# A change to a kernel

A Trainium2 kernel in raw Bass. Each change is traced through the code before it is run; then its result is given, and at the end why.

## The inputs

From the reference program:

~~~python
D_MODEL = 1024
BATCH = 1
SEQ = 512
DEPTH = 1
DEC_BATCH = 8
DEC_SEQ = 4
PAST_LEN = 4096
PAGE_SIZE = 128
HEAD_DIM = D_MODEL // 16
NSA_HEADS = 6
NSA_KV_HEADS = 2
NSA_GROUP = NSA_HEADS // NSA_KV_HEADS
NSA_WIDTH = NSA_HEADS * HEAD_DIM
NSA_KV_WIDTH = NSA_KV_HEADS * HEAD_DIM
CMP_BLOCK = 32
CMP_STRIDE = 16
CMP_HIDDEN = 2 * HEAD_DIM
SLC_BLOCK = 64
SLC_TOP = 8
NSA_WINDOW = 512
FORCE_SCORE = 1.0e4
DIL_PAIRS = ((128, 1), (512, 4), (2048, 16))
DIL_HEADS_PER_PAIR = 2
DIL_HEADS = DIL_HEADS_PER_PAIR * len(DIL_PAIRS)
DIL_WIDTH = DIL_HEADS * HEAD_DIM
POOL_WINDOWS = (2, 4, 8, 16)
POOL_WIDTH = D_MODEL // 4
POOL_GROUP_WIDTH = POOL_WIDTH // len(POOL_WINDOWS)
POOL_BUF = max(POOL_WINDOWS) - 1
MIX_WIDTH = NSA_WIDTH + DIL_WIDTH + POOL_WIDTH
IN_SPLITS = (NSA_WIDTH, 6 * NSA_KV_WIDTH, 3 * NSA_HEADS, 3 * DIL_WIDTH, POOL_WIDTH)
IN_COLS = sum(IN_SPLITS)
D_FF = 2816
Q_BLOCK = 128
NORM_EPS = 1e-6
SCALE = HEAD_DIM ** -0.5
~~~

The reference program's inputs, by name, type and shape:

~~~text
x_prompt: float32 [1, 512, 1024]
x_sample: float32 [8, 4, 1024]
cache_cmp_kv: float32 [1, 320, 128, 2, 2, 64]
cache_slc_kv: float32 [1, 320, 128, 2, 2, 64]
cache_win_kv: float32 [1, 8, 512, 2, 2, 64]
cache_dil0_kv: float32 [1, 8, 128, 2, 2, 64]
cache_dil1_kv: float32 [1, 8, 512, 2, 2, 64]
cache_dil2_kv: float32 [1, 8, 2048, 2, 2, 64]
state_pool: float32 [1, 8, 15, 256]
page_table: int32 [8, 32]
w_in: float32 [1, 1024, 2578]
w_out: float32 [1, 1024, 1024]
norm_gain: float32 [1, 3, 1024]
qk_gain: float32 [1, 6, 64]
ffn_in: float32 [1, 2, 1024, 5632]
ffn_out: float32 [1, 2, 2816, 1024]
cmp_w1: float32 [1, 2, 2048, 128]
cmp_b1: float32 [1, 2, 128]
cmp_w2: float32 [1, 2, 128, 64]
pool_w: float32 [1, 4, 64, 64]
pool_scale: float32 [1, 256]
~~~

## The kernel

This version passes the check below. Parts that the changes do not touch are left out, as marked.

~~~python
from contextlib import ExitStack
import numpy as np
import concourse.bass as bass
from concourse import mybir
F32 = mybir.dt.float32
F32R = mybir.dt.float32r
I32 = mybir.dt.int32
U32 = mybir.dt.uint32
ALU = mybir.AluOpType
ACT = mybir.ActivationFunctionType
AX = mybir.AxisListType
P = 128
D = 1024
KD = D // P
TP, NB, TS = 512, 8, 4
NS = NB * TS
T = TP + NS
HALF = T // 2
# ... lines 19 to 24 stand in the diff
BCH = FCH // 2
COLS = 2578
SLOT = BCH * P
RING = 4
# ... lines 29 to 46 left out
def const_layout():
    at, out = 0, {}
# ... lines 49 to 58 left out
CL, CN = const_layout()
def constants():
    c = np.zeros((P, CN), np.float32)
    def put(name, a):
        at, rows, n = CL[name]
        c[:rows, at:at + n] = a.reshape(rows, n)
# ... lines 65 to 84 left out
    last = np.zeros((P, 1))
# ... lines 86 to 97 left out
def sample_masks():
# ... lines 99 to 104 left out
    new = part("new").reshape(P, NB, 3, NB, TS)
    new[0:40] = NEG
    for t in range(TS):
        part("dil_old")[32 + t:40:TS, 256:256 + t] = NEG
        for b in range(NB):
            new[t:24:TS, b, 0, b, 0:t + 1] = 0.0
            new[32 + t:40:TS, b, 0, b, 0:t + 1] = 0.0
# ... lines 112 to 123 stand in the diff
        ctx.enter_context(nc.allow_non_contiguous_dma(reason="small transposed tables"))
        def sb(name, shape, dt=F32):
            return ctx.enter_context(nc.sbuf_tensor(name, shape, dt))
        def sem(name):
            return ctx.enter_context(nc.semaphore(name))
        FLOATS = dict(XT=KD * T, H=KD * T, BIG=5 * COLS, WR=2 * RING * SLOT, QTR=11 * TP, CKT=NB * 256, CV=NB * 2 * P,
                      VV=5 * 640, CO=CN, GB=4 * HALF)
        total = sum(8 * -(-n // 8) for n in FLOATS.values()) + 8
        sb("arena", [P, total])
        base = -(-(nc.sbuf_base - 4 * total) // 32) * 32
        place, at = {}, base
# ... lines 135 to 137 left out
        def put(name, shape, region, off=0, dt=F32):
            return nc.alloc_sbuf_tensor_at(name, shape, dt, offset=place[region] + 4 * off)
        XT = put("XT", [P, KD, T], "XT")
        HN = put("HN", [P, KD * T], "H")
        HNH = put("HNH", [P, KD, T], "H", dt=F32R)
        BIG = put("BIG", [P, 5 * COLS], "BIG")
        HIDH = put("HIDH", [P, BCH, T], "BIG", dt=F32R)
        HIDL = put("HIDL", [P, BCH, T], "BIG", BCH * T, dt=F32R)
        WR = put("WR", [P, 2 * RING * SLOT], "WR")
        WLO = put("WLO", [P, RING, SLOT], "WR", dt=F32R)
        WHI = put("WHI", [P, RING, SLOT], "WR", RING * SLOT, dt=F32R)
        QTR = put("QTR", [P, 11 * TP], "QTR")
        HNL = put("HNL", [P, KD, T], "QTR", dt=F32R)
        HNS = put("HNS", [P, KD, P], "QTR", KD * T, dt=F32R)
        CKT = put("CKT", [P, NB, 256], "CKT")
# ... lines 153 to 156 left out
        NG = sb("NG", [P, 3, KD])
        QG = sb("QG", [P, 6, HD])
        B1 = sb("B1", [P, 2])
        W2 = sb("W2", [P, 2, HD])
        PW = sb("PW", [P, 2, HD])
# ... lines 162 to 168 stand in the diff
        PTI = sb("PTI", [NPG, NB], I32)
        PTF = sb("PTF", [NPG, NB])
        GT = sb("GT", [P, 5, 18])
        SM = sb("SM", [P, 600])
        QA = sb("QA", [P, NB, 24])
        QD = sb("QD", [P, 3, NB, 8])
        QN = sb("QN", [P, 11, NS])
        GW = sb("GW", [P, NB, 3, 24])
        OP = sb("OP", [P, NB, 2, 24])
        SA = sb("SA", [P, 16])
        RT = sb("RT", [P, 5])
        PS = ctx.enter_context(nc.psum_tensor("PS", [P, 8, 512], F32))
        HNk = HN[:, :].rearrange("p (k t) -> p k t", k=KD)
        MIXT = HNk
# ... lines 183 to 188 left out
        def const(name):
            at, rows, n = CL[name]
            return CO[0:rows, at:at + n]
        ident, ones = const("ident"), const("ones")
        eps = const("eps")
        RB = GB[:, 0, :, :]
        SQ, SQA = GB[:, 0, :, :], GB[:, 1, :, :]
        RBf, SQAf = (t.rearrange("p h t -> p (h t)") for t in (RB, SQA))
        ld = {n: sem("ld_" + n) for n in ("const", "cw1", "small", "x", "page", "cw1b", "pieces")}
        d_ch = sem("dve_chain")
        g_rows = [sem("g_rows0"), sem("g_rows1")]
# ... lines 200 to 206 stand in the diff
        w_hi, w_lo, w_used = sem("w_hi"), sem("w_lo"), sem("w_used")
        rs = [{n: sem(f"rms{r}_{n}") for n in ("sq", "sum", "root", "f", "hi", "lo")} for r in range(3)]
        ff = [{n: sem(f"ffn{f}_{n}") for n in ("silu", "free", "mul", "hi", "lo")} for f in range(2)]
        pj_mm, pj_ev = sem("pj_mm"), sem("pj_ev")
        hn_ss, hn_rt, qn, p_ch = sem("hn_ss"), sem("hn_rt"), sem("qn"), sem("pool_chain")
        q_padded = sem("q_padded")
        qt_mm, qt_act, qt_dve = sem("qt_mm"), sem("qt_act"), sem("qt_dve")
        st_cmp, st_out = sem("st_cmp"), sem("st_out")
        pc = {n: sem("pc_" + n) for n in ("tr", "ev", "mm", "rows", "turn", "silu", "w", "ss", "rt", "n", "t", "ev2")}
        po = {n: sem("po_" + n) for n in ("st", "stev", "dl", "mm", "ev")}
        pa = {n: sem("pa_" + n) for n in ("s", "sev", "nb", "exp", "p", "t", "tev", "pv", "oev",
                                          "cs", "cnb", "cexp", "cp")}
        sc = {n: sem("sc_" + n) for n in ("gx", "gm", "s", "mx", "mt", "dg", "bc", "sub", "exp", "sum", "den",
                                          "im", "imt", "pv", "rows", "turn", "ix")}
        sa = {n: sem("sa_" + n) for n in ("pack", "pads", "turn", "copied", "ks", "nba", "expa", "ria", "nbb", "expb", "rib",
                                          "pva", "oea", "pvb", "oeb", "zero", "vn", "ex")}
        ld_kv = [[sem(f"ld_kv{u}_pair{g}") for g in range(4)] for u in range(2)]
        ld_mask = sem("ld_mask")
        ld_wd = [sem("ld_wd0"), sem("ld_wd1")]
        wo_ev = sem("wo_ev")
        mx = {n: sem("mix_" + n) for n in ("hi", "lo")}
        y_tr, y_ev, y_out = sem("y_tr"), sem("y_ev"), sem("y_out")
        cpy = sem("state_copies")
        pj_lo = sem("pj_low_rows")
        block = ctx.enter_context(nc.Block())
        XIN = [WR[:, 10240:11264], QTR[:, 4608:5632], VV[:, :, :].rearrange("p a b -> p (a b)")[:, 2176:3200],
# ... lines 233 to 243 stand in the diff
        CW1L = [put("CW1L0", [P, 16, P], "WR", 8192, dt=F32R), put("CW1L1", [P, 16, P], "CKT", dt=F32R)]
# ... lines 245 to 251 stand in the diff
        SQT = GB[:, :, :, :].rearrange("p a b c -> p (a b c)")
        CW1B = WR[:, 0:4096].rearrange("p (v c e) -> p v c e", v=2, c=16)
        PCS = HN[0:32, 0:4096]
        o = 8192
        UT = WR[:, o:o + 1056].rearrange("p (c t) -> p c t", c=2)
        UTS = WR[:, o + 1056:o + 1360].rearrange("p (c b t) -> p c b t", c=2, b=NB)
        PTC = WR[:, o + 1360:o + 2384].rearrange("p (v s n) -> p v s n", v=2, s=8)
        HRW = WR[0:63, 4096 + 3208:4096 + 3464]
        HIDP = WR[:, o + 2384:o + 2512].rearrange("p (q n) -> p q n", q=4)
        PST = WR[0:120, o + 2512:o + 2768]
# ... lines 262 to 273 left out
        SB = BIG[:, 0:4608].rearrange("p (u b n) -> p u b n", u=3, b=3)
        PTS = BIG[:, 4608:6144].rearrange("p (u n) -> p u n", u=3)
        SC = BIG[:, 12032:12800].rearrange("p (h n) -> p h n", h=6)
        SS = SM[:, 0:110].rearrange("p (t n) -> p t n", t=5)
# ... lines 278 to 280 left out
        MX, DEN, WT, NBI = (SM[:, 144 + 9 * n:153 + 9 * n].rearrange("p (u n) -> p u n", u=3) for n in range(4))
# ... lines 282 to 306 left out
        KV = [WR[:, 0:TS * KVT], BIG[:, 0:TS * KVT]]
# ... lines 308 to 315 left out
        KPK = [GBf[0:SEL7, 512 * n:512 * (n + 1)].rearrange("p (j c) -> p j c", j=4) for n in range(2)]
        DEC = put("DEC", [P, 9280], "QTR")
        QX = DEC[:, 0:18 * P]
# ... lines 319 to 323 left out
        OEA, OEB, VN, ETD = DEC[:, 6592:6720], DEC[:, 7104:7488], DEC[:, 7616:8128], DEC[:, 8128:9280]
# ... lines 325 to 328 left out
        MXA, NBA, SUA, RIA = (SA[:, n:n + 1] for n in range(4))
# ... lines 330 to 335 left out
        IMT = CS[:, 1538:1666].rearrange("p (c r) -> p c r", c=2)
        IM = CS[0:64, 1666:1922]
        SCR, M8 = CS[0:64, 1922:1986], CS[0:64, 1986:1994]
        GX = CS[0:NS, 1994:2570].rearrange("p (c n) -> p c n", c=3)
# ... lines 340 to 366 left out
        def windows(V, link, u, a, b_, dl, n0, n, head):
            src, dst = u, a
            for step, w in enumerate((2, 4, 8, 16)):
# ... lines 370 to 383 left out
                if head:
                    link(V.tensor_tensor(d, dst[r, c][..., m:n], pw.to_broadcast([HD, n - m]), ALU.mult))
                    ins = V.tensor_tensor(d, d, u[r, c][..., m:n], ALU.subtract)
                else:
                    ins = V.scalar_tensor_tensor(d, dst[r, c][..., m:n], pw, u[r, c][..., m:n], ALU.mult, ALU.subtract)
                if step < 3:
                    link(ins)
                src, dst = dst, (b_ if dst is a else a)
            return ins
# ... lines 393 to 410 stand in the diff
                    sl = (first + gs) % RING
                    if used is not None:
                        sp.wait_ge(w_used, used + gs)
                    dst = RAW[:, sl, 0:KD * P].rearrange("p (k n) -> p k n", k=KD)
                    sp.dma_start(dst, src[:, :, bass.ds(c * P + gs * FF, P)]).then_inc(landed[sl], 16)
            def ffn_loads(f):
                for blk in range(2):
# ... lines 418 to 435 left out
                    src = I["ffn_out"][0, f].rearrange("(k p) n -> p k n", p=P)[:, blk * BCH:(blk + 1) * BCH, :]
                    for oc in range(KD):
                        sl = (L + oc) % RING
                        sp.wait_ge(w_used, L + oc - RING + 1)
                        sp.dma_start(RAW[:, sl, :].rearrange("p (k n) -> p k n", k=BCH),
                                     src[:, :, oc * P:(oc + 1) * P]).then_inc(landed[sl], 16)
# ... lines 442 to 458 left out
            sp.dma_start(PST, I["state_pool"][0].rearrange("b t c -> (b t) c")).then_inc(ld["pieces"], 16)
# ... lines 460 to 482 left out
            for dst, src in states():
                sp.dma_start(dst, src).then_inc(st_out, 16)
                n_states += 1
            assert n_states == N_STATES
            def load_wd(b):
# ... lines 488 to 490 left out
                sp.dma_start(KDL0[x], I["cache_dil0_kv"][0, b].rearrange("p x h d -> p (x h d)")).then_inc(ld_wd[x], 16)
# ... lines 492 to 495 left out
                kv = KV[x][SEL7:SEL7 + TS, :].rearrange("p (t n) -> p t n", t=TS)
                new = O["slc_s"][0, b].rearrange("t x h d -> t (x h d)").unsqueeze(1).to_broadcast([TS, TS, 256])
                for h in range(2):
                    sp.dma_start(kv[:, :, h * 1024 + 768:h * 1024 + 1024], new).then_inc(ld_wd[x], 16)
# ... lines 500 to 507 left out
            sp.dma_start(MASK, I["consts"][:, CN:CN + MASK_COLS]).then_inc(ld_mask, 16)
# ... lines 509 to 522 left out
            for tt in range(5):
                R = tile_rows(tt)
                sp.wait_ge(y_ev, 2 * (tt + 1))
                dst = O["y_p"][0, tt * P:(tt + 1) * P, :] if tt < 4 else O["y_s"].rearrange("b t n -> (b t) n")
                sp.dma_start(dst, YO[0:R, tt, :]).then_inc(y_out, 16)
            sp.wait_ge(y_out, 16 * 5)
            sp.wait_ge(st_out, 16 * n_states)
# ... lines 530 to 546 stand in the diff
            for name, src, w in (("dil2_s", "cache_dil2_kv", 2048), ("dil1_s", "cache_dil1_kv", 512),
                                 ("win_s", "cache_win_kv", 512), ("dil0_s", "cache_dil0_kv", 128)):
                for b in range(NB):
                    pieces.append((O[name][0, b].rearrange("t x h d -> t (x h d)")[0:w - TS, :],
                                   I[src][0, b].rearrange("t x h d -> t (x h d)")[TS:w, :], copied))
                    copied += w - TS
            pieces.append((O["pool_s"][0][:, 0:15 - TS], I["state_pool"][0][:, TS:15], copied))
            assert len(pieces) == N_COPIES
            for dst, src, before in pieces:
                pool.wait_ge(w_used, 4 + 66 * before // copied)
                pool.dma_start(dst, src).then_inc(cpy, 16)
            n_link = [0]
            def link(ins):
                n_link[0] += 1
                ins.then_inc(p_ch, 1)
                pool.wait_ge(p_ch, n_link[0])
# ... lines 563 to 602 left out
            for b in range(2, NB):
                pool.wait_ge(sa["pva"], b - 1)
                load_slc(b)
        @block.tensor
# ... lines 607 to 613 stand in the diff
                if i == 0:
                    pe.wait_ge(ld["x"], 80)
                else:
                    pe.wait_ge(x_ev, i)
                if X_AT(i) >= 7:
                    pe.wait_ge(w_copied, (X_AT(i) + 1) // 4 - 1)
                bank = x_bank(i)
                if i < KD:
                    for t in range(4):
                        mm = pe.transpose(PS[:, bank, t * P:(t + 1) * P], XIN[t][:, i * P:(i + 1) * P], ident)
                else:
                    for k in range(KD):
                        mm = pe.transpose(PS[:, bank, k * NS:(k + 1) * NS], XIN[4][0:NS, k * P:(k + 1) * P],
                                          ident[0:NS, 0:NS])
                mm.then_inc(x_tr, 1)
            def rms(r):
                if r == 0:
                    pe.wait_ge(ld["const"], 16)
                pe.wait_ge(rs[r]["sq"], 1)
                for hf in range(2):
# ... lines 634 to 654 stand in the diff
                    pe.wait_ge(silu_done, n - 1)
                out = PS[:, 4 + n % 2, :].rearrange("p (h m) -> p h m", h=2)
                for x in range(4):
                    j, c = x // 2, x % 2
                    w = 8 * c + 2 * q + j
                    hi, lo = CW1H[:, kv, w, :], CW1L[kv][:, w, :]
                    pe.matmul(out, hi, pt[:, 0, j, :, c:c + 256], start=(q == 0 and x == 0), stop=False)
                    pe.matmul(out, hi, pt[:, 1, j, :, c:c + 256], start=False, stop=False)
                    mm = pe.matmul(out, lo, pt[:, 0, j, :, c:c + 256], start=False, stop=(q == 3 and x == 3))
                    if x == 3:
                        mm.then_inc(m_done, 1)
                    if x in after:
                        after[x]()
            def x_sums():
                pe.wait_ge(ld["const"], 16)
# ... lines 670 to 674 left out
            def second(n):
                kv = n % 2
                if n == 0:
                    pe.wait_ge(ld["small"], SMALL)
# ... lines 679 to 683 left out
                turned = sum(X_AT(i) + 1 < 4 * n + 4 for i in range(KD + 1))
                if turned:
                    pe.wait_ge(x_ev, turned)
                for ct in range(2):
                    for h in range(2):
                        c = (ct * 2 + h) * HD
# ... lines 690 to 702 stand in the diff
                    after[2] = lambda X=X: second(X // 4 - 1)
                for i in range(KD + 1):
                    if X == X_AT(i):
                        after[0] = lambda i=i: turn_x(i)
                hidden(X, after)
            second(2 * NB - 1)
            pe.wait_ge(w_copied, 2 * NB)
            def three(out, a, b, first, last):
# ... lines 711 to 819 left out
            for m in range(ITEMS):
# ... lines 821 to 823 left out
                for tt in range(5):
                    R = tile_rows(tt)
                    src = QP[0:R, tt, m, :, :].rearrange("p h d -> p (h d)") if m < 3 else \
# ... lines 827 to 832 left out
            pe.wait_ge(ld["pieces"], 32)
# ... lines 834 to 865 left out
            def importance():
                pe.wait_ge(sc["im"], 1)
                for ct in range(2):
                    mm = pe.transpose(PS[0:64, 5, ct * P:(ct + 1) * P], IMT[:, ct, :], ident)
                mm.then_inc(sc["imt"], 1)
                for b in range(NB):
                    for ct in range(2):
                        mm = pe.matmul(PS[:, 6, b * 24:(b + 1) * 24], CV[:, b, ct, :], ECM[:, ct, b * 24:(b + 1) * 24],
# ... lines 874 to 880 stand in the diff
                    for s in range(8):
                        mm = pe.matmul(PS[0:63, 2, kv * P:(kv + 1) * P], PTC[:, kv, s, c:c + 63],
                                       CW1B[:, kv, 8 * c + s, :], start=(c == 0 and s == 0), stop=(c == 1 and s == 7))
                if kv == 0:
# ... lines 885 to 888 left out
            for kv in range(2):
# ... lines 890 to 908 left out
            pe.transpose(PS[0:SEL7, 7, 0:64], ROWS.rearrange("p s r -> p (s r)"), ident[0:64, 0:64]).then_inc(sc["turn"], 1)
            pe.wait_ge(pc["n"], 1)
            pe.transpose(PS[:, 2, 0:31], CKP, ident[0:31, 0:31]).then_inc(pc["t"], 1)
# ... lines 912 to 915 left out
            def scores(u):
# ... lines 917 to 928 left out
                for x, b in enumerate(U["br"]):
                    B = U["s0"] + x
# ... lines 931 to 936 left out
            def turn(u, x):
                U = units[u]
                B = 3 * u + x
# ... lines 940 to 949 left out
            def values(u, x):
                U = units[u]
                B = 3 * u + x
# ... lines 953 to 991 left out
                turns(("T", b, x), tiles, w)
# ... lines 993 to 1018 left out
            def slc_values(b):
# ... lines 1020 to 1023 left out
                kv = KV[b % 2].rearrange("p (t h n) -> p t h n", t=TS, h=2)
                for t in range(TS):
                    for j in range(4):
                        R = SEL7 if j < 3 else SEL7 + TS
# ... lines 1028 to 1030 left out
            def wd_values(b):
# ... lines 1032 to 1037 left out
                at = lambda t, j: t[:, j * 256 + P:(j + 1) * 256]
# ... lines 1039 to 1113 left out
            for tt in range(5):
                R = tile_rows(tt)
# ... lines 1116 to 1123 left out
        def _(act):
            act.dma_start(NG[:, :, :], I["norm_gain"][0].rearrange("r (k p) -> p r k", p=P)).then_inc(ld["small"], 16)
            act.dma_start(QG[:, :, :].rearrange("p a d -> p (a d)"),
                          I["qk_gain"].rearrange("l a d -> l (a d)").to_broadcast([P, 6 * HD])).then_inc(ld["small"], 16)
            act.dma_start(PT8[:, :], I["page_table"]).then_inc(ld["small"], 16)
            act.dma_start(B1[:, :], I["cmp_b1"][0].rearrange("v e -> e v")).then_inc(ld["small"], 16)
            act.dma_start(W2[:, :, :], I["cmp_w2"][0].rearrange("v e d -> e v d")).then_inc(ld["small"], 16)
            for q in range(2):
                act.dma_start(PW[q * HD:(q + 1) * HD, :, :],
                              I["pool_w"][0].rearrange("(c q) i e -> q i c e", q=2)[q]).then_inc(ld["small"], 16)
            act.dma_start(PSC[:, :], I["pool_scale"][0].rearrange("(c p) -> p c", p=P)).then_inc(ld["small"], 16)
            def lead(L, n, it=0, step=0, shift=0):
# ... lines 1136 to 1150 stand in the diff
                    act.wait_ge(ld["small"], SMALL)
                if n:
                    act.wait_ge(w_done, n)
                act.activation(HIDC[:, :, 0:255], PS[:, 4 + n % 2, :].rearrange("p (h m) -> p h m", h=2)[:, :, 0:255], ACT.Silu,
                               bias=B1[:, n % 2:n % 2 + 1]).then_inc(silu_done, 1)
            def rms(r):
                if r == 0:
                    act.wait_ge(ld["const"], 16)
# ... lines 1159 to 1181 stand in the diff
                    act.wait_ge(ld["const"], 16)
                    act.wait_ge(rs[0]["sum"], 1)
                    act.activation(RBf[:, 0:TP], PS[:, 7, :], ACT.Sqrt, bias=eps, scale=1.0 / D)
                    act.activation(RBf[:, TP:T], PS[:, 6, TP // 2:TP // 2 + NS], ACT.Sqrt, bias=eps, scale=1.0 / D)\
                        .then_inc(rs[0]["root"], 1)
            def parts(r):
                for hf in range(2):
                    t = slice(hf * HALF, (hf + 1) * HALF)
                    for k in range(KD):
                        act.wait_ge(rs[r]["f"], hf * KD + k + 1)
                        act.activation(HNH[:, k, t], HNF[:, k, t], ACT.Copy).then_inc(rs[r]["hi"], 1)
            def ffn(f, after):
                for blk in range(2):
                    L0 = L_FFN[f] + blk * L_BLOCK
                    e0 = blk * (BCH + KD)
                    def chunk(m, it, step, nxt):
# ... lines 1198 to 1206 left out
                        act.activation(HIDH[:, row, :], HIDF[:, row, :], ACT.Copy).then_inc(ff[f]["hi"], 1)
# ... lines 1208 to 1212 left out
                    for oc in range(KD):
# ... lines 1214 to 1222 left out
                        if f == 0 and blk == 1:
                            act.wait_ge(rs[1]["f"], oc + 1)
                            act.activation(HNH[:, oc, 0:TP], HNF[:, oc, 0:TP], ACT.Copy)
                            act.activation(HNS[:, oc, 0:NS], HNF[:, oc, TP:T], ACT.Copy).then_inc(rs[1]["hi"], 1)
# ... lines 1227 to 1265 left out
            for kv in range(2):
                act.wait_ge(pc["tr"], kv + 1)
                for h in range(2):
                    for s in range(2):
                        src = PS[h * HD:(h + 1) * HD, kv, :].rearrange("p (s u n) -> p s u n", s=8, u=2)[:, :, s, :]
                        last = act.activation(PTC[s * HD:(s + 1) * HD, kv, :, h * 32:(h + 1) * 32], src, ACT.Copy)
# ... lines 1272 to 1288 left out
            def exps(u):
# ... lines 1290 to 1295 left out
                for x, b in enumerate(U["br"]):
                    n = (i + 1 - b["j0"]) * P
                    y = x if U["nsa"] else 0
                    last = act.activation(SB[:, u % 3, x, 0:n], SB[:, u % 3, x, 0:n], ACT.Exp,
                                          bias=NBI[:, u % 3, y:y + 1], scale=SCALE, accum_out=DEN[:, u % 3, x:x + 1])
                last.then_inc(pa["exp"], 1)
            def tevac(u):
                U = units[u]
                for x in range(3):
                    B = 3 * u + x
# ... lines 1306 to 1342 left out
            for b in range(NB + 1):
# ... lines 1344 to 1377 left out
                if b < NB:
                    name = ("EA", b)
                    R = SEL7 + TS
# ... lines 1381 to 1387 left out
                    for t in range(TS):
                        r = slice(32 * t, 32 * t + 6)
                        last = act.activation(OEA[r, :], PS[r, 6, t * P:(t + 1) * P], ACT.Copy, scale=RIA[r, :])
                    last.then_inc(sa["oea"], 1)
# ... lines 1392 to 1396 left out
            for k in range(KD):
                act.activation(MIXH[:, k, :], MIXT[:, k, :], ACT.Copy).then_inc(mx["hi"], 1)
# ... lines 1399 to 1403 left out
            for x in range(1, 10, 2):
                R = tile_rows(x // 2)
                act.wait_ge(y_tr, x + 1)
                act.wait_ge(y_ev, x)
                act.activation(YO[0:R, x // 2, 512:1024], PS[0:R, x % 4, :], ACT.Copy).then_inc(y_ev, 1)
        @block.vector
        def _(dve):
            n_link = [0]
            def link(ins):
                n_link[0] += 1
                ins.then_inc(d_ch, 1)
                dve.wait_ge(d_ch, n_link[0])
            V = nc.vector
# ... lines 1417 to 1432 stand in the diff
                    link(V.tensor_tensor(SQA, x, x, ALU.mult))
                    return
                link(V.tensor_tensor(SQ, x, x, ALU.mult))
                ins = V.tensor_tensor(SQA, SQA, SQ, ALU.add)
                if k < KD - 1:
                    link(ins)
                else:
                    ins.then_inc(rs[r]["sq"], 1)
            def inverse(n):
                dve.wait_ge(rs[0]["root"], 1)
                t = RBf[:, n * (T // 4):(n + 1) * (T // 4)]
                ins = V.reciprocal(t, t)
                if n == 3:
                    link(ins)
            def remain(L, n, it=0, step=0):
                sl = L % RING
# ... lines 1449 to 1461 stand in the diff
                dst = CV[:, n // 2, :, :] if n % 2 else CKb[:, n // 2, :, :]
                V.tensor_copy(dst, PS[:, 6 + n % 2, 0:256].rearrange("p (c n) -> p c n", c=2)).then_inc(w_copied, 1)
            def cw_lo(v):
# ... lines 1465 to 1486 stand in the diff
                    inverse(X + 7 - NCH)
                if X == NCH - 1:
                    remain(0, KD * P)
# ... lines 1490 to 1503 left out
            def hn(r):
# ... lines 1505 to 1508 left out
                for hf in range(2):
# ... lines 1510 to 1512 left out
                    for k in range(KD + 1):
# ... lines 1514 to 1516 left out
                        if k:
                            dve.wait_ge(rs[r]["hi"], hf * KD + k)
                            V.tensor_tensor(HNL[:, k - 1, t], HNF[:, k - 1, t], HNH[:, k - 1, t].bitcast(F32),
                                            ALU.subtract).then_inc(rs[r]["lo"], 1)
# ... lines 1521 to 1576 left out
            for n in range(4):
                last = V.tensor_copy(CKT[:, 2 * n:2 * n + 2, :],
# ... lines 1579 to 1590 left out
            def squares_of(n):
# ... lines 1592 to 1596 left out
                for R, ts in ((P, (0, 2)), (P, (2, 4)), (NS, (4, 5))):
# ... lines 1598 to 1601 left out
                    ins = V.tensor_reduce(SS[0:R, ts[0]:ts[1], off:off + nh], q.rearrange("p (t n d) -> p t n d", t=nt, d=HD),
# ... lines 1603 to 1607 left out
            def scale_by(n):
                c, nh, g, off = SECTIONS[n]
                dve.wait_ge(hn_rt, n + 1)
                for R, ts, nt in ((P, slice(0, 4), 4), (NS, slice(4, 5), 1)):
# ... lines 1612 to 1616 left out
                    if n == 0:
                        for h in range(2):
                            ins = V.tensor_tensor(QP[0:R, ts, :, h, :], x[:, :, 3 * h:3 * h + 3, :],
                                                  gain.to_broadcast([R, nt, 3, HD]), ALU.mult)
                    else:
                        ins = V.tensor_tensor(x, x, gain.to_broadcast([R, nt, nh, HD]), ALU.mult)
# ... lines 1623 to 1637 left out
            for m in range(ITEMS):
                dve.wait_ge(qt_mm, m + 1)
                dst = QN[:, m, :] if m < IT_U else UTS[:, m - IT_U, :, 15:19]
                src = PS[:, 2 * (m % 4) + 1, 0:NS]
                if m >= IT_U:
                    src = src.rearrange("p (b t) -> p b t", b=NB)
# ... lines 1644 to 1647 left out
            for h in range(2):
                r = slice(h * HD, (h + 1) * HD)
                for g in range(3):
                    V.tensor_copy(QA[r, :, (h * 3 + g) * TS:(h * 3 + g + 1) * TS],
                                  QN[r, g, :].rearrange("p (b t) -> p b t", b=NB))
                    ins = V.tensor_copy(QD[r, g, :, h * TS:(h + 1) * TS],
# ... lines 1654 to 1658 left out
            for c in range(3):
                ins = V.tensor_tensor(GX[:, c, :].rearrange("p (b h t) -> p b h t", b=NB, h=6), own,
# ... lines 1661 to 1663 left out
            for c in range(2):
                last = V.tensor_copy(UTS[:, c, :, 0:15], PS[:, 4, c * P:c * P + 120].rearrange("p (b t) -> p b t", b=NB))
# ... lines 1666 to 1696 left out
            for ct in range(2):
                ins = V.tensor_reduce(IMT[:, ct, :].rearrange("p (n t) -> p n t", t=TS),
# ... lines 1699 to 1751 left out
            def lift(u):
# ... lines 1753 to 1758 left out
                for x, b in enumerate(U["br"]):
                    B = U["s0"] + x
# ... lines 1761 to 1763 left out
                    if n:
                        src, dst = PS[:, B % 3, 0:n * P], s[:, 0:n * P]
# ... lines 1766 to 1778 left out
                else:
                    for x, b in enumerate(U["br"]):
                        ins = V.tensor_reduce(MX[:, u % 3, x:x + 1], SB[:, u % 3, x, 0:(i + 1 - b["j0"]) * P], AX.X,
# ... lines 1782 to 1823 left out
            def pack(b, t):
# ... lines 1825 to 1828 left out
                for h in range(2):
                    u = t * KVT + h * 1024
                    src = KV[b % 2][0:SEL7, u:u + 1024].rearrange("p (j c) -> p j c", j=4)
                    ins = V.tensor_copy(KPK[t % 2][:, :, h * HD:(h + 1) * HD], src[:, :, h * HD:(h + 1) * HD])
# ... lines 1833 to 1840 left out
            def pads(b):
# ... lines 1842 to 1848 left out
                for g in (1, 2):
                    at = (5 + 4 * g) * P + 32
                    ins = V.tensor_copy(diagonal(QX[:, at:at + 4 * (P + 1)]),
# ... lines 1852 to 1898 left out
            for h in range(2):
                r = slice(h * HD, (h + 1) * HD)
                for g in range(3):
                    ins = V.tensor_copy(MIXT[r, 3 + g, TP:T].rearrange("p (b t) -> p b t", b=NB),
# ... lines 1903 to 1919 left out
            for x in range(0, 10, 2):
                R = tile_rows(x // 2)
# ... lines 1922 to 1939 left out
def kernel(**inputs):
# ... lines 1941 to 1943 left out
    arrays, ins, outs = {}, {}, {}
# ... lines 1945 to 1948 left out
    for name, a in given.items():
        arrays[f"in_{name}"] = a
        ins[name] = nc.dram_tensor(f"in_{name}", a.shape, mybir.dt.from_np(a.dtype), kind="ExternalInput").ap()
    for name, shape in _OUTS:
        outs[name] = nc.dram_tensor(f"out_{name}", shape, F32, kind="ExternalOutput").ap()
# ... lines 1954 to 1956 left out
~~~

## The check

Each version is built for the chip and then run in the instruction-level simulator with its race detector on. The run must end, and the outputs must be finite and agree with the reference within bounds. A version can fail by a data race, a semaphore race, a deadlock, NaN or inf, wrong values, a read of memory that it has not written, or a refusal by the build. The simulator fills memory that was never written with NaN and refuses most reads of bytes that still belong to an earlier tile. The race detector takes semaphore waits and drains, with what follows from them, as order. Queue order serves between TensorE's matmuls and transposes, except in the row-tile case below; on another engine it does not order a compute instruction's write after an earlier compute instruction's read, whatever the distance. It also counts as data races, when nothing orders them, two engines on one PSUM bank and 32-partition quadrant, reads included; two matmuls from different row tiles of one tiling mode into one bank and quadrant; and two Pool instructions in which different Q7 cores both read or both write the same 16 partitions, the cores being counted from each operand's start partition. A wait on an engine's compute instruction covers its earlier compute instructions. Most reads of SBUF or PSUM bytes last written under another tensor's name are refused, padding included.

## Change 1, to the kernel above

~~~diff
--- before.py
+++ after.py
@@ -19,6 +19,7 @@
 QT_TILES = TP // P
 PAGE, PAST = 128, 4096
 NPG = PAST // PAGE
+NPIECE = NPG // 4
 HD = 64
 FF = 2816
 FCH = FF // P
@@ -112,12 +113,13 @@
             new[32 + t:40:TS, b, 1:3, b, t] = 0.0
     return m
 def row_in_page():
-    return (np.arange(P) % 8).astype(np.float32)[:, None]
+    p = np.arange(P)
+    return (p % 8 * 4 + p // 32).astype(np.float32)[:, None]
 def page_selectors():
-    s = np.zeros((NPG, 2, P), np.float32)
-    for half in range(2):
-        s[half * 16 + np.arange(P) // 8, half, np.arange(P)] = 1.0
-    return s.reshape(NPG, 2 * P)
+    s = np.zeros((NPG, NPIECE, P), np.float32)
+    for g in range(NPIECE):
+        s[4 * g + np.arange(P) % 32 // 8, g, np.arange(P)] = 1.0
+    return s.reshape(NPG, NPIECE * P)
 def build(nc, I, O):
     ctx = ExitStack()
     with ctx:
@@ -162,7 +164,7 @@
         PSC = sb("PSC", [P, 2])
         RIP = sb("RIP", [P, 1])
         I8 = sb("I8", [64, 8], U32)
-        IXC = sb("IXC", [P, 2, NB], U32)
+        IXC = sb("IXC", [P, NPIECE, NB], U32)
         IXS = sb("IXS", [SEL7, 64], U32)
         PT8 = sb("PT8", [NB, NPG], I32)
         PT8F = sb("PT8F", [NB, NPG])
@@ -200,7 +202,7 @@
         ix = sem("page_index_steps")
         cw_parts = sem("cw1_parts")
         x_tr, x_ev = sem("x_tr"), sem("x_ev")
-        t_done, ev_act, ev_dve = sem("t_done"), sem("ev_act"), sem("ev_dve")
+        pt_turned, pt_hi, pt_lo = sem("pt_turned"), sem("pt_hi"), sem("pt_lo")
         m_done, silu_done, w_done, w_copied = sem("m_done"), sem("silu_done"), sem("w_done"), sem("w_copied")
         ck_ss, ck_n, ck_t = sem("ck_ss"), sem("ck_root_then_normal"), sem("ck_turned_then_copied")
         landed = [sem(f"ring{s}_landed") for s in range(RING)]
@@ -233,11 +235,13 @@
                CV[:, 4:8, :, :].rearrange("p b c n -> p (b c n)"), GB[:, :, :, :].rearrange("p a b c -> p (a b c)")[:, 0:D]]
         X_AT = lambda i: 5 + 2 * i
         x_bank = lambda i: 6 + (X_AT(i) + 1) // 4 % 2
-        PB = [t[:, 0:8192].rearrange("p (h n) -> p h n", h=2) for t in (WR, BIG)]
+        PB = [t[:, 0:8192].rearrange("p (g n) -> p g n", g=NPIECE) for t in (WR, BIG)]
         YO = BIG[:, 0:5 * D].rearrange("p (t n) -> p t n", t=5)
         PCW = 258
         CHUNK = 2 * 2 * 2 * PCW
         PTX = [put(f"PT{n}", [P, 2, 2, 2, PCW], r, at + n % 2 * CHUNK, dt=F32R)
+               for n, (r, at) in enumerate((("BIG", 8192), ("BIG", 8192), ("H", 0), ("H", 0)))]
+        PTR = [put(f"PR{n}", [P, 2, 2, 2, PCW], r, at + n % 2 * CHUNK)
                for n, (r, at) in enumerate((("BIG", 8192), ("BIG", 8192), ("H", 0), ("H", 0)))]
         HIDC = BIG[:, 12320:12832].rearrange("p (u n) -> p u n", u=2)
         CW1H = put("CW1H", [P, 2, 16, P], "QTR", dt=F32R)
@@ -245,7 +249,7 @@
         NCH = 8 * NB
         CW1 = [t.rearrange("p (c e) -> p c e", c=16)
                for t in (HN[:, 0:2048], CKT[:, :, :].rearrange("p b n -> p (b n)"))]
-        SELP = QTR[0:NPG, 4096:4096 + 2 * P].rearrange("p (s m) -> p s m", s=2)
+        SELP = QTR[0:NPG, 4096:4096 + NPIECE * P].rearrange("p (s m) -> p s m", s=NPIECE)
         CK = VV[:, :, :].rearrange("p a b -> p (a b)")[:, 0:2048]
         CKS = CKT[:, :, :].rearrange("p b n -> p (b n)")
         QP = VV[:, :, :].rearrange("p a b -> p (a b)")[:, 0:5 * 384].rearrange("p (t g h d) -> p t g h d", t=5, g=3, h=2)
@@ -393,18 +397,22 @@
         @block.sync
         def _(sp):
             sp.dma_start(PTI[:, :], I["page_table"].rearrange("b n -> n b")).then_inc(ld["page"], 16)
-            sp.dma_start(SELP, I["selp"].rearrange("p (s m) -> p s m", s=2)).then_inc(ld["page"], 16)
+            sp.dma_start(SELP, I["selp"].rearrange("p (s m) -> p s m", s=NPIECE)).then_inc(ld["page"], 16)
             sp.dma_start(RIP[:, :], I["rip"]).then_inc(ld["page"], 16)
             sp.dma_start(ident, I["consts"][:, 0:P]).then_inc(ld["page"], 16)
-            w1 = I["cmp_w1"][0].rearrange("v (c p) e -> v p c e", p=P)
-            sp.dma_start(CW1[0], w1[0]).then_inc(ld["cw1"], 16)
-            sp.wait_ge(g_rows[0], 32)
-            sp.dma_start(CW1[1], w1[1]).then_inc(ld["cw1b"], 16)
+            w1 = I["cmp_w1"][0].rearrange("v (c a w d) e -> v c a d w e", c=2, a=4, w=8)
+            def cw_loads(v, landing):
+                for c in range(2):
+                    for a in range(4):
+                        sp.dma_start(CW1[v][32 * a:32 * a + 32, 8 * c:8 * c + 8, :], w1[v, c, a]).then_inc(landing, 16)
+            cw_loads(0, ld["cw1"])
+            sp.wait_ge(g_rows[0], 16 * NPIECE)
+            cw_loads(1, ld["cw1b"])
             for t in range(4):
                 sp.dma_start(XIN[t], I["x_prompt"][0, t * P:(t + 1) * P, :]).then_inc(ld["x"], 16)
             sp.dma_start(XIN[4][0:NS, :], I["x_sample"].rearrange("b t n -> (b t) n")).then_inc(ld["x"], 16)
             sp.dma_start(CO[:, P:CN], I["consts"][:, P:CN]).then_inc(ld["const"], 16)
-            sp.wait_ge(t_done, 16 * (NB - 1))
+            sp.wait_ge(pt_turned, 8 * (NB - 1))
             def chunk_loads(f, first, c, used):
                 src = I["ffn_in"][0, f].rearrange("(k p) n -> p k n", p=P)
                 for gs in range(2):
@@ -530,17 +538,17 @@
             sp.wait_ge(cpy, 16 * N_COPIES)
         @block.gpsimd
         def _(pool):
-            cmp_rows = I["cache_cmp_kv"][0].rearrange("n (r s) x h d -> (n r) (s x h d)", s=16)
+            cmp_rows = I["cache_cmp_kv"][0].rearrange("n (r s) x h d -> (n r) (s x h d)", s=4)
             slc_rows = I["cache_slc_kv"][0].rearrange("n (r s) x h d -> (n r) (s x h d)", s=4)
             pool.wait_ge(ix, 3)
             for b in range(NB):
                 if b == 1:
-                    pool.wait_ge(g_rows[0], 32)
+                    pool.wait_ge(g_rows[0], 16 * NPIECE)
                 if b >= 2:
-                    pool.wait_ge(t_done, 16 * (b - 1))
-                for half in range(2):
-                    pool.indirect_dma_start(PB[b % 2][:, half, :], None, cmp_rows,
-                                            bass.IndirectOffsetOnAxis(ap=IXC[:, half, b:b + 1], axis=0))\
+                    pool.wait_ge(pt_turned, 8 * (b - 1))
+                for g in range(NPIECE):
+                    pool.indirect_dma_start(PB[b % 2][:, g, :], None, cmp_rows,
+                                            bass.IndirectOffsetOnAxis(ap=IXC[:, g, b:b + 1], axis=0))\
                         .then_inc(g_rows[b % 2], 16)
             pieces = []
             copied = 0
@@ -607,7 +615,7 @@
         def _(pe):
             pe.wait_ge(ld["page"], 64)
             pe.wait_ge(ix, 1)
-            for s in range(2):
+            for s in range(NPIECE):
                 mm = pe.matmul(PS[:, 7, s * NB:(s + 1) * NB], SELP[:, s, :], PTF[:, :], start=True, stop=True)
             mm.then_inc(ix, 1)
             def turn_x(i):
@@ -634,21 +642,9 @@
                     mm = pe.matmul(PS[:, hf, 0:HALF], ones, SQA[:, hf, :], start=True, stop=True)
                 mm.then_inc(rs[r]["sum"], 1)
             pe.wait_ge(ix, 3)
-            def turn_pieces(X, p):
-                b, kv, q = X // 8, X // 4 % 2, X % 4
-                if X % 8 == 0 and p == 0:
-                    pe.wait_ge(g_rows[b % 2], 32 * (b // 2 + 1))
-                if X >= 2:
-                    pe.wait_ge(ev_dve, 2 * (X - 2) + p + 1)
-                for j in range(2):
-                    c = (4 * q + 2 * j + p) * 256 + kv * P
-                    for half in range(2):
-                        mm = pe.transpose(PS[:, 2 * (X % 2) + p, j * 256 + half * P:j * 256 + (half + 1) * P],
-                                          PB[b % 2][:, half, c:c + P], ident)
-                mm.then_inc(t_done, 1)
             def hidden(X, after):
                 n, kv, q, pt = X // 4, X // 4 % 2, X % 4, PTX[X % 4]
-                pe.wait_ge(ev_dve, 2 * (X + 1))
+                pe.wait_ge(pt_lo, X + 1)
                 if X in (0, 4):
                     pe.wait_ge(cw_parts, 2 + X // 2)
                 if q == 0 and n >= 2:
@@ -690,13 +686,8 @@
                         mm = pe.matmul(PS[:, 6 + n % 2, c:c + HD], HIDC[:, h, ct * P:(ct + 1) * P], W2[:, kv, :],
                                        start=True, stop=True)
                 mm.then_inc(w_done, 1)
-            for X in range(2):
-                for p in range(2):
-                    turn_pieces(X, p)
             for X in range(NCH):
                 after = {}
-                if X + 2 < NCH:
-                    after = {2 * p + 1: (lambda X=X, p=p: turn_pieces(X + 2, p)) for p in range(2)}
                 if X == NCH - 10:
                     after[0] = x_sums
                 if X >= 4 and X % 4 == 0:
@@ -874,7 +865,7 @@
                                        start=(ct == 0), stop=(ct == 1))
                 mm.then_inc(sc["pv"], 1)
             rows_max()
-            pe.wait_ge(ld["cw1b"], 32)
+            pe.wait_ge(ld["cw1b"], 144)
             pe.wait_ge(pc["ev"], 2)
             for kv in range(2):
                 for c in range(2):
@@ -1136,15 +1127,16 @@
                 sl = L % RING
                 act.wait_ge(landed[sl], it * (4 * step) + 16 * (L // RING + 1))
                 act.activation(WHI[:, sl, 0:n], RAW[:, sl, 0:n], ACT.Copy).then_inc(w_hi, 1)
-            def evac_hi(X, p):
-                act.wait_ge(t_done, 2 * X + p + 1)
-                if X >= 4:
-                    act.wait_ge(m_done, X - 3)
-                for h in range(2):
-                    last = act.activation(PTX[X % 4][p * HD:(p + 1) * HD, 0, :, h, 0:256],
-                                          PS[h * HD:(h + 1) * HD, 2 * (X % 2) + p, :].rearrange("p (j n) -> p j n", j=2),
-                                          ACT.Copy)
-                last.then_inc(ev_act, 1)
+            def pieces_hi(X):
+                act.wait_ge(pt_turned, X + 1)
+                act.activation(PTX[X % 4][:, 0, :, :, 0:256], PTR[X % 4][:, 1, :, :, 0:256], ACT.Copy).then_inc(pt_hi, 1)
+            def x_copied(i):
+                act.wait_ge(x_tr, i + 1)
+                if i < KD:
+                    act.activation(XT[:, i, 0:TP], PS[:, x_bank(i), :], ACT.Copy).then_inc(x_ev, 1)
+                else:
+                    act.activation(XT[:, :, TP:T], PS[:, x_bank(i), 0:KD * NS].rearrange("p (k t) -> p k t", k=KD), ACT.Copy)\
+                        .then_inc(x_ev, 1)
             def silu(n):
                 act.wait_ge(m_done, 4 * (n + 1))
                 if n == 0:
@@ -1159,23 +1151,24 @@
                 act.wait_ge(rs[r]["sum"], 1)
                 act.activation(RB, PS[:, 0:2, 0:HALF], ACT.Sqrt, bias=eps, scale=1.0 / D).then_inc(rs[r]["root"], 1)
             def cw_hi(v):
-                act.wait_ge(ld["cw1b" if v else "cw1"], 16)
+                act.wait_ge(ld["cw1b" if v else "cw1"], 128)
                 act.activation(CW1H[:, v, :, :], CW1[v], ACT.Copy).then_inc(cw_parts, 1)
             cw_hi(0)
             for X in range(2):
-                for p in range(2):
-                    evac_hi(X, p)
+                pieces_hi(X)
             for X in range(NCH):
                 if X == 0:
                     act.wait_ge(cw_parts, 2)
                 if X + 2 < NCH:
-                    for p in range(2):
-                        evac_hi(X + 2, p)
-                    if X == 1:
+                    pieces_hi(X + 2)
+                    if X == 0:
                         cw_hi(1)
                 elif X == NCH - 1:
                     lead(0, KD * P)
                     lead(1, KD * P)
+                for i in range(KD + 1):
+                    if X == X_AT(i):
+                        x_copied(i)
                 if X % 4 == 3:
                     silu(X // 4)
                 if X == NCH - 9:
@@ -1417,16 +1410,9 @@
             dve.wait_ge(ld["page"], 64)
             V.tensor_copy(PTF[:, :], PTI[:, :]).then_inc(ix, 1)
             dve.wait_ge(ix, 2)
-            V.tensor_scalar(IXC[:, :, :], PS[:, 7, 0:2 * NB].rearrange("p (s b) -> p s b", s=2), 8.0, RIP[:, 0:1],
+            V.tensor_scalar(IXC[:, :, :], PS[:, 7, 0:NPIECE * NB].rearrange("p (s b) -> p s b", s=NPIECE), 32.0, RIP[:, 0:1],
                             ALU.mult, ALU.add).then_inc(ix, 1)
             V.memset(HIDC[:, :, 255:256], 0.0)
-            def x_copied(i):
-                dve.wait_ge(x_tr, i + 1)
-                if i < KD:
-                    V.tensor_copy(XT[:, i, 0:TP], PS[:, x_bank(i), :]).then_inc(x_ev, 1)
-                else:
-                    V.tensor_copy(XT[:, :, TP:T], PS[:, x_bank(i), 0:KD * NS].rearrange("p (k t) -> p k t", k=KD))\
-                        .then_inc(x_ev, 1)
             def square(r, k):
                 x = XT[:, k, :].rearrange("p (h t) -> p h t", h=2)
                 if k == 0:
@@ -1449,13 +1435,21 @@
                 dve.wait_ge(w_hi, it * step + (L + 1))
                 V.tensor_tensor(WLO[:, sl, 0:n], RAW[:, sl, 0:n], WHI[:, sl, 0:n].bitcast(F32), ALU.subtract)\
                     .then_inc(w_lo, 1)
-            def evac_lo(X, p):
-                dve.wait_ge(ev_act, 2 * X + p + 1)
-                for h in range(2):
-                    pt = PTX[X % 4][p * HD:(p + 1) * HD, :, :, h, 0:256]
-                    src = PS[h * HD:(h + 1) * HD, 2 * (X % 2) + p, :].rearrange("p (j n) -> p j n", j=2)
-                    last = V.tensor_tensor(pt[:, 1], src, pt[:, 0].bitcast(F32), ALU.subtract)
-                last.then_inc(ev_dve, 1)
+            def turn_pieces(X):
+                b, kv, q = X // 8, X // 4 % 2, X % 4
+                if X % 8 == 0:
+                    dve.wait_ge(g_rows[b % 2], 16 * NPIECE * (b // 2 + 1))
+                if X >= 4:
+                    dve.wait_ge(m_done, X - 3)
+                at = q * 256 + kv * P
+                src = PB[b % 2][:, :, at:at + P].rearrange("p g (h j d) -> p j h g d", h=2, j=2)
+                for j in range(2):
+                    ins = V.transpose(PTR[X % 4][:, 1, j, :, 0:256].rearrange("p h (g i) -> p h g i", g=NPIECE), src[:, j])
+                ins.then_inc(pt_turned, 1)
+            def pieces_lo(X):
+                dve.wait_ge(pt_hi, X + 1)
+                V.tensor_tensor(PTX[X % 4][:, 1, :, :, 0:256], PTR[X % 4][:, 1, :, :, 0:256], PTX[X % 4][:, 0, :, :, 0:256].bitcast(F32),
+                                ALU.subtract).then_inc(pt_lo, 1)
             CKb = CK.rearrange("p (b c n) -> p b c n", b=NB, c=2)
             def rows_out(n):
                 dve.wait_ge(w_done, n + 1)
@@ -1465,22 +1459,23 @@
                 dve.wait_ge(cw_parts, 2 * v + 1)
                 V.tensor_tensor(CW1L[v][:, :, :], CW1[v], CW1H[:, v, :, :].bitcast(F32), ALU.subtract)\
                     .then_inc(cw_parts, 1)
+            for pt in PTX:
+                link(V.memset(pt[:, :, :, :, 256:PCW].bitcast(F32), 0.0))
             cw_lo(0)
-            dve.wait_ge(cw_parts, 2)
-            for pt in PTX:
-                V.memset(pt[:, :, :, :, 256:PCW].bitcast(F32), 0.0)
-            for X in range(2):
-                for p in range(2):
-                    evac_lo(X, p)
+            turn_pieces(0)
+            turn_pieces(1)
+            pieces_lo(0)
+            turn_pieces(2)
+            pieces_lo(1)
             for X in range(NCH):
+                if X + 3 < NCH:
+                    turn_pieces(X + 3)
                 if X + 2 < NCH:
-                    for p in range(2):
-                        evac_lo(X + 2, p)
-                if X == 1:
+                    pieces_lo(X + 2)
+                if X == 0:
                     cw_lo(1)
-                for i in range(KD + 1):
-                    if X == X_AT(i):
-                        x_copied(i)
+                if X == NCH // 2 - 8:
+                    dve.wait_ge(x_ev, KD + 1)
                 if X % 4 == 0 and NCH // 2 - 8 <= X < NCH - 8:
                     square(0, (X + 8 - NCH // 2) // 4)
                 if NCH - 7 <= X < NCH - 3:
~~~

### Trace

1. The diff, in order.
- `NPIECE = NPG // 4`, which is 8. `row_in_page` becomes `p % 8 * 4 + p // 32`. `page_selectors` becomes [32, 8*128]. `IXC` becomes [P, 8, NB].
- Semaphores `t_done`, `ev_act`, `ev_dve` give way to `pt_turned`, `pt_hi`, `pt_lo`.
- `PB` is viewed as 8 pieces of 1024. New fp32 tensors `PTR` lie on the bytes of `PTX`. `SELP` grows to 1024 columns of QTR.
- SP: each `CW1[v]` load becomes 8 DMAs. Waits become 128 on `g_rows[0]` and 56 on `pt_turned`.
- Pool: 8 gathers per sequence, index step 32.
- PE: `turn_pieces` is gone, `hidden` waits on `pt_lo`, and the `cw1b` wait becomes 144.
- ACT: `pieces_hi` and `x_copied` are new there, and `cw_hi(1)` moves to X == 0.
- DVE: 32x32 transposes, `pieces_lo`, the pad memsets of `PTX` moved ahead of `cw_lo(0)`, and the `cw_parts` wait of 2 removed.

2. Does the index give the right tokens? Partition p = 32a + r with r = 8m + w takes page 4g + m and row 4w + a, each row being 4 tokens. The token is 128(4g+m) + 16w + 4a + s = 16(32g + r) + 4a + s. `32.0` times the page plus `RIP` is the row number, since a page has 128/4 = 32 rows. First trip p=0: row 0. Middle p=45: a=1, r=13, m=1, w=5, row 21 of page 4g+1. Last p=127: row 31 of page 4g+3. The mapping is consistent.

3. Do the transposes meet the weights? `at = q*256 + kv*P` picks token s=q and kind kv. The view `p g (h j d) -> p j h g d` has d=32. A 32x32 block transpose inside quadrant a gives partition 32a + d', column 32g + r, holding token 16(32g+r)+4a+q, dimension 32j + d'. The weight row for (c,a,w,d) is 1024c + 256a + 32w + d. With `w = 8 * c + 2 * q + j` that is token 16c + 4a + q and dimension 32j + d. They agree. The Trainium skill's VectorE page says that a DVE transpose works on independent 32x32 blocks, which is what this layout uses. No numerical fault appears here.

4. Are the load counts right? `cw_loads` issues 2*4 = 8 DMAs of 16, so 128 each; `cw_hi` waits 128. The later `cw1b` wait was 32 = 16+16, now 128+16 = 144. `g_rows[b % 2]` gains 128 per sequence: DVE waits 128, 128, 256, ..., 512. Pool at b=2 waits `pt_turned` 8, after X=0..7; at b=7 it waits 48. SP waits 56, after b=6, the last user of WR. The counts close.

5. Does the larger `SELP`, QTR 4096 to 5120, hit `XIN[1]` at QTR 4608 to 5632? SP loads XIN after `g_rows[0]` reaches 128; those gathers follow `ix` 3, which follows the matmuls that read SELP. Ordered. CW1H ends at 4096, so it is clear.

6. Is `PTR` over `PTX` read under the right name? The transpose writes PR{n}, part 1, columns 0:256. `pieces_hi` reads that and writes PT{n}, part 0. `pieces_lo` reads PR part 1 and PT part 0, then writes PT part 1 over the same bytes, element for element. PE reads PT only, and column 256 when c=1. That column is supposed to come from the memset under PT, so the survival of the memset matters.

7. What lies under the pads? `PTX[2]` is at region H, offset 0, length CHUNK = 2064; its pads are at 258k + 256 and 258k + 257 for k = 0..7: 256, 514, 772, 1030, 1288, 1546, 1804, 2062. `CW1[0]` is `HN[:, 0:2048]`, and `HN` is at H offset 0. Seven of the eight pad pairs lie inside CW1[0].

   The old code ran `cw_lo(0)`, then `dve.wait_ge(cw_parts, 2)`, then the memsets, so both the load and its reads came first. Now `link(V.memset(pt[:, :, :, :, 256:PCW].bitcast(F32), 0.0))` comes before `cw_lo(0)`.

   Does an earlier wait order the memset after the load? DVE has waited on `ld["page"]` 64 and `ix` 2. The first counts four page and constant DMAs issued by SP; the second is PE's selector matmuls. Neither touches `ld["cw1"]`. The DMA page of the Trainium skill says that completion is not FIFO per issuing engine and that DMAs are ordered only by completion semaphores, so the `page` count says nothing of CW1's writes, which SP issues later anyway.

   Does something hold the load until the memset ends? SP issues `cw_loads(0, ld["cw1"])` directly after the four page DMAs with no wait. So the eight DMA writes into CW1[0] and the memset of PTX[2] write common bytes with no order in either direction. `link` on `d_ch` only makes DVE wait for itself. The suspicion stands.

8. What would follow in data? If the memset is later, weight columns can become zeros under PT's name before `cw_hi(0)` reads HN. If the load is later, weights sit in PTX[2]'s pad when PE reads column 256 at X=2. Either is a second fault, behind the unordered pair of writes.

9. The removed `cw_parts` wait would also have guarded H against the new `turn_pieces(2)`, which writes PTR[2] over CW1[0]. Here `pieces_lo(0)` stands before it: it waits `pt_hi` 1, ACT's `pieces_hi(0)` waited `pt_turned` 1, and that wait covers DVE's earlier `cw_lo(0)`. ACT's own read in `cw_hi(0)` is covered by `cw_parts` 1. This transpose is ordered. `turn_pieces(3)` starts at 2064 in H, past CW1[0].

10. Reuse and deadlock: `turn_pieces(X+3)` waits `m_done` X, so PE has ended `hidden(X-1)`, the last reader of that slot. `hidden(X)` needs `pt_lo` X+1, written two DVE trips earlier. At X=0 DVE runs turn 3, lo 2, then `cw_lo(1)`, which waits for ACT's `cw_hi(1)` after `pieces_hi(2)`; ACT needs only the `cw1b` load. At the end turn 63 waits `m_done` 60. No cycle. `x_copied` for i=8 runs at X=21 on ACT, before DVE's wait for 9 at X=24.

11. Weighed: layout, counts, SELP overlap and slot reuse close. The memset of PTX[2] against the CW1[0] load is unordered on every schedule and comes at the kernel's start, ahead of any bad read it causes. The race detector should report that pair of SBUF writes first.

Verdict before the run: it fails with a data race (chance of passing: 5 in 100).

### Result

The version read memory that it had not written, or went out of bounds.

~~~text
RuntimeError: Attempt to read data for sbuf tensor HN_50 (id: 8) accessed memory that's potentially conflicting with
  - PT2_69 (line 141, 
~~~

## Trying a fix

Step 7 found this fault. `HN_50` in the message holds `CW1[0]`; `PT2_69` is `PTX[2]`, whose pads the advanced memset writes. The message is cut after line 141. The memsets must follow both readers of `CW1[0]`, which `cw_parts` 2 establishes.

~~~diff
--- before.py
+++ after.py
@@ -1460,7 +1460,8 @@
                 V.tensor_tensor(CW1L[v][:, :, :], CW1[v], CW1H[:, v, :, :].bitcast(F32), ALU.subtract)\
                     .then_inc(cw_parts, 1)
+            cw_lo(0)
+            dve.wait_ge(cw_parts, 2)
             for pt in PTX:
                 link(V.memset(pt[:, :, :, :, 256:PCW].bitcast(F32), 0.0))
-            cw_lo(0)
             turn_pieces(0)
             turn_pieces(1)
~~~

`cw_lo(0)` waits for `cw_hi(0)`, which waits for all eight loads; count 2 then also completes the DVE read before any pad is written. ACT needs nothing from the memsets to reach that count, so no cycle appears. `link` counts stay the same, and the pads still precede `pt_lo`. The main risk is a fault in the new transposes or in left-out users of H that the early stop hid; the printed slots and counts close. Chance of passing: 79 in 100.

The patched version passed the check.

The run confirms that waiting for both readers before the memsets removes the refusal, and that nothing else in change 1 fails the check; the patched version was not run on a chip. It cures the fault. It gives up only the early placing of the pads. `PTX[0]`, `PTX[1]` and `PTX[3]` lie clear of `CW1[0]` and could have stayed early, a split that no run tested.

## Why change 1 failed

The check's rule decides: most reads of bytes last written under another tensor's name are refused. Before the change, `dve.wait_ge(cw_parts, 2)` stood between the reads of `CW1[0]` and the memsets.

A chip could be harmed too (not run): weights may become zeros before they are split. If the load lands last, weights stay in the pads, but reach only column 255 of each half, which `silu` does not read.

The trace in hindsight. Steps 7 and 8 found the true cause. Step 11 went wrong: "The race detector should report that pair of SBUF writes first." It assumed, unchecked, that an unordered pair is reported before the refused read that it leads to. Step 8 already held that outcome: zeros "under PT's name before `cw_hi(0)` reads HN". The check as printed refuses such a read, and `cw_hi(0)` reads `CW1[0]` at the kernel's start, directly after its load; that made the ownership refusal a rival to weigh.

Step 8 calls either outcome a second fault. Both come from the same missing order, and the patched version has neither. Step 9 holds for the failing version, through the wait on `pt_hi` in `pieces_lo(0)`.

To carry over. When a memset moves ahead of a wait and its tensor shares bytes with a load under another name, check who reads those bytes next and under which name: the refused read may be reported before the race.
